# A change to a kernel

A Trainium2 kernel in raw Bass. Each change is traced through the code before it is run; then its result is given, and at the end why.

## The inputs

From the reference program:

~~~python
D_MODEL = 1024
BATCH = 1
SEQ = 2048
DEPTH = 1
D_CONV = D_MODEL
CONV_WIDTH = 3
HEAD_DIM = 64
N_HEADS = D_MODEL // HEAD_DIM
N_KV_HEADS = 2
GROUP = N_HEADS // N_KV_HEADS
D_ATTN = N_HEADS * HEAD_DIM
D_KV = N_KV_HEADS * HEAD_DIM
WINDOW = 128
BLOCK = WINDOW
ROPE_THETA = 10000.0
RMS_EPS = 1e-6
SPLITS = (D_CONV, D_CONV, D_CONV, D_CONV, D_ATTN, D_KV, D_KV, D_ATTN, D_MODEL, D_MODEL)
D_IN = int(sum(SPLITS))
SPLIT_IDX = [int(s) for s in np.cumsum(SPLITS)[:-1]]
kernel_name = "hybrid_shortconv_swa_sink_gated_merge"
_drawn_inputs = setup_inputs
def setup_inputs(seed: int = 0) -> dict:
    key = jax.random.key(seed)
    ks = jax.random.split(key, 10)
    f32 = jnp.float32
    x = jax.random.normal(ks[0], (BATCH, SEQ, D_MODEL), f32)
    g_pre = 1.0 + 0.05 * jax.random.normal(ks[1], (DEPTH, D_MODEL), f32)
    g_post = 1.0 + 0.05 * jax.random.normal(ks[2], (DEPTH, D_MODEL), f32)
    w_in = jax.random.normal(ks[3], (DEPTH, D_MODEL, D_IN), f32) * D_MODEL ** -0.5
    w_conv = jax.random.normal(ks[4], (DEPTH, CONV_WIDTH, D_CONV), f32) * CONV_WIDTH ** -0.5
    sinks = 0.5 * jax.random.normal(ks[5], (DEPTH, N_HEADS), f32)
    w_proj_conv = jax.random.normal(ks[6], (DEPTH, D_CONV, D_MODEL), f32) * D_CONV ** -0.5
    w_proj_attn = jax.random.normal(ks[7], (DEPTH, D_ATTN, D_MODEL), f32) * D_ATTN ** -0.5
    w_out = jax.random.normal(ks[8], (DEPTH, D_MODEL, D_MODEL), f32) * D_MODEL ** -0.5
    return {"x": x, "g_pre": g_pre, "g_post": g_post, "w_in": w_in, "w_conv": w_conv,
            "sinks": sinks, "w_proj_conv": w_proj_conv, "w_proj_attn": w_proj_attn, "w_out": w_out}
def setup_inputs(seed=0):
    import zlib
    import numpy as np
    out = dict(_drawn_inputs(seed))
    spreads = {}
    factors = {'sinks': 8.0}
    for name, (base, spread) in spreads.items():
        noise = np.random.default_rng([zlib.crc32(name.encode()), seed]).standard_normal(out[name].shape)
        drawn = base * np.exp(spread * noise) if base else spread * noise
        out[name] = __import__('jax').numpy.asarray(drawn.astype(out[name].dtype))
    for name, factor in factors.items():
        out[name] = (out[name] * factor).astype(out[name].dtype)
    return out
~~~

## The kernel

This version passes the check below. Parts that the changes do not touch are left out, as marked.

~~~python
from contextlib import ExitStack
import numpy as np
import concourse.bass as bass
from concourse import mybir
F32 = mybir.dt.float32
F32R = mybir.dt.float32r
ACT = mybir.ActivationFunctionType
ALU = mybir.AluOpType
P = 128
SEQ, D = 2048, 1024
KT = D // P
T = 512
NQ = SEQ // T
TT = T // P
HEADS, HD, KVH = 16, 64, 2
UNIT_HEADS = 4
GROUPS = HEADS // UNIT_HEADS
# ... lines 18 to 24 stand in the diff
def build(nc, x, wjobs, g_pre, g_post, w_conv, sinks, tables, masks, out):
    ctx = ExitStack()
    with ctx:
# ... lines 28 to 31 left out
        def sem(name):
            return ctx.enter_context(nc.semaphore(name))
# ... lines 34 to 36 left out
        m_hi = sbuf("m_hi", [P, KT, T], F32R)
        m_lo = sbuf("m_lo", [P, KT, T], F32R)
        za = sbuf("za", [P, KT, T])
        gates = sbuf("gates", [P, 2 * KT, T])
        ga, gb = gates[:, 0:KT, :], gates[:, KT:2 * KT, :]
# ... lines 42 to 49 left out
        ident = sbuf("ident", [P, P])
        gpre = sbuf("gpre", [P, D])
        taps = sbuf("taps", [P, KT, 3])
        sink = sbuf("sink", [P, HEADS])
        halo = sbuf("halo", [P, KT, 2])
# ... lines 55 to 62 left out
        mean = sbuf("mean", [P, 2 * TT])
        msq = sbuf("msq", [P, 2 * TT])
        rstd = sbuf("rstd", [P, 2 * TT])
# ... lines 66 to 71 stand in the diff
        c_u = work[:, 3 * T:4 * T + 2]
        xs = gpost = work[:, 0:D]
        v_raw = gb[:, 0, :]
        rot = [gb[:, 1 + i, :] for i in range(2)]
        qr = [gb[:, (3, 6)[i], :] for i in range(2)]
        silu_tmp = [gb[:, 4 + i, :] for i in range(2)]
# ... lines 78 to 83 stand in the diff
        s_ps = psum("s_ps", [P, UNIT_HEADS, 2 * P])
        t_ps = psum("t_ps", [P, KT, P])
        o_ps = psum("o_ps", [P, UNIT_HEADS, P])
        v_ps = psum("v_ps", [P, TT, KVH, HD])
# ... lines 88 to 93 stand in the diff
        w_loaded = [sem(f"w_loaded{i}") for i in range(2)]
        w_hi_ready = sem("w_hi_ready")
# ... lines 96 to 102 stand in the diff
        x_rstd = sem("x_rstd")
        x_normed = sem("x_normed")
        h_transposed = sem("h_transposed")
# ... lines 106 to 109 left out
        rot_ready = sem("rot_ready")
        rot_scaled = sem("rot_scaled")
        roped = sem("roped")
        rope_hi = sem("rope_hi")
        rope_lo = sem("rope_lo")
# ... lines 115 to 117 left out
        gate_sig = sem("gate_sig")
# ... lines 119 to 135 left out
        halo_in = sem("halo_in")
        tap_done = sem("tap_done")
        z_sig = sem("z_sig")
        ua_mixed = sem("ua_mixed")
        ua_hi_ready = sem("ua_hi_ready")
        ua_ready = sem("ua_ready")
# ... lines 142 to 145 left out
        tail_loaded = sem("tail_loaded")
        y_transposed = sem("y_transposed")
        y_mean = sem("y_mean")
        y_msq = sem("y_msq")
        y_rstd = sem("y_rstd")
# ... lines 151 to 177 stand in the diff
            sp.dma_start(sink[:, :], sinks.broadcast_to([P, HEADS])).then_inc(consts_loaded, 16)
            def load_pair(q, pair, nxt):
                for k in range(2):
                    sp.wait_ge(w_lo_ready, done(q, pair, k))
                    sp.dma_start(w_raw[:, k, :], wjobs[2 * nxt + k]).then_inc(w_loaded[k], 16)
            def loads(q, first, end):
                with sp.Fori(first, end) as pair:
                    load_pair(q, pair, pair + 1)
            def load_rope(q):
# ... lines 187 to 192 stand in the diff
                    with sp.Fori(0, TT) as t:
                        load_pair(q, YA + 2 * t, YA + 2 * t + 1)
                        sp.wait_ge(ua_ready, KT * (q + 1))
                        sp.wait_ge(h_transposed, TT * (q + 1) + t)
                        sp.dma_start(xs, x[bass.ds((q + 1) * T + t * P, P), :]).then_inc(xs_loaded, 16)
                        load_pair(q, YA + 2 * t + 1, YA + 2 * t + 2)
                    load_pair(q, Y, Y + 1)
                sp.wait_ge(m_ready, KT * (q + 1))
                if not last:
                    sp.wait_ge(h_transposed, TT * (q + 2))
                sp.dma_start(x_last, x[bass.ds(q * T, T), :].rearrange("(t p) d -> p t d", p=P)).then_inc(tail_loaded, 16)
# ... lines 204 to 211 stand in the diff
                quarter(q, False)
# ... lines 213 to 222 stand in the diff
                        pe.wait_ge(w_lo_ready, done(q, pair, k) - 1 + kt // (KT // 2))
                    if kt == KT - 1 and tiles is not None:
                        pe.wait_ge(tiles, per_quarter * (q + 1))
                    for n, (w, moving) in enumerate(((w_lo[k], hi), (w_hi[k], lo), (w_hi[k], hi))):
                        ins = nc.tensor.matmul(gemm[k][:, :], w[:, kt, :], moving[:, kt, :],
                                               start=kt == 0 and n == 0, stop=kt == KT - 1 and n == 2)
                    if kt % (KT // 2) == KT // 2 - 1:
                        ins.then_inc(half_job, 1)
            def jobs(q, first, end, *operand):
                with pe.Fori(first, end) as pair:
                    for k in range(2):
                        job(q, pair, k, *operand)
            h, m = (h_hi, h_lo), (m_hi, m_lo)
            ub = (qu[:, 0:HEADS:2, :], qu[:, 1:HEADS:2, :])
            def transpose_h(ready, src, dst, read=0):
                pe.wait_ge(x_normed, ready)
                if read:
                    pe.wait_ge(h_ready, read)
                for c in range(KT):
                    ins = nc.tensor.transpose(dst[:, c, :], src[:, c * P:(c + 1) * P], ident[:, :])
# ... lines 243 to 249 stand in the diff
                    for part in (1, 0):
                        ins = nc.tensor.matmul(s_ps[:, head, :], qu[:, UNIT_HEADS * g + head, b * P:(b + 1) * P],
                                               kk[:, g // 2, part, b * P:(b + 2) * P], start=part == 1, stop=part == 0)
                ins.then_inc(scores_ready, 1)
            def transpose_p(q, u):
                pe.wait_ge(probs_ready, unit(q, u))
                for part in range(2):
                    for head in range(UNIT_HEADS):
                        ins = nc.tensor.transpose(t_ps[:, UNIT_HEADS * part + head, :],
                                                  prob[u % 2][:, head, part * P:(part + 1) * P], ident[:, :])
                ins.then_inc(pt_ready, 1)
            def values(q, u):
# ... lines 262 to 267 left out
                for n in range(4):
                    part, pt = n // 2, (pt_lo, pt_hi)[n % 2][u % 2]
# ... lines 270 to 295 stand in the diff
                    else:
                        with pe.Fori(0, TT // 2) as i:
                            job(q, first + 2 * i, 0, *operand)
                            job(q, first + 2 * i, 1, *operand)
                            job(q, first + 2 * i + 1, 0, *operand)
# ... lines 301 to 319 stand in the diff
        @block.scalar
        def _(act):
            def copy(dst, src):
                return nc.scalar.activation(dst, src, ACT.Copy)
            def rotate(q, pair, k):
                act.wait_ge(half_job, done(q, pair, k))
                for a in range(4):
                    b = a ^ 1
                    ins = copy(rot[k][32 * b:32 * b + 32, :], gemm[k][32 * a:32 * a + 32, :])
                ins.then_inc(rot_ready, 1)
            def q_hi(q, n, k, head):
                act.wait_ge(roped, q * ROPED + n + 1)
                copy(qu[0:HD, head, :], qr[k][0:HD, :])
                copy(qu[HD:P, head + 1, :], qr[k][HD:P, :]).then_inc(rope_hi, 1)
            def exps(q, u, k):
                act.wait_ge(negmax_ready, unit(q, u))
                for head in range(UNIT_HEADS):
                    nc.scalar.activation(prob[k][:, head, :], prob[k][:, head, :], ACT.Exp,
                                         bias=negmax[:, k, head:head + 1], accum_out=rowsum[:, k, head:head + 1])
                nc.scalar.activation(sinkd[:, k, :], sinkd[:, k, :], ACT.Exp).then_inc(exp_done, 1)
            def split_p(q, u, k):
                act.wait_ge(pt_ready, unit(q, u))
                copy(pt_hi[k], t_flat.rearrange("p (a n) -> p a n", a=2)).then_inc(pt_hi_ready, 1)
            def move_o(q, u):
                act.wait_ge(o_ready, unit(q, u))
                copy(otmp[0:HD, :, :], o_ps[HD:P, 0:UNIT_HEADS:2, :])
                copy(otmp[HD:P, :, :], o_ps[0:HD, 1:UNIT_HEADS:2, :]).then_inc(o_moved, 1)
            def ub_hi(q, u, b, g):
                act.wait_ge(ub_gated, unit(q, u))
                copy(qu[:, UNIT_HEADS * g:UNIT_HEADS * (g + 1):2, bass.ds(b * P, P)], att[:, :, :])\
                    .then_inc(ub_hi_ready, 1)
            def merge_sigmoid(row):
                nc.scalar.activation(gates[:, row, :], gates[:, row, :], ACT.Sigmoid).then_inc(merge_sig, 1)
            def yb_hi(q, tile):
                act.wait_ge(merged, q * KT + tile + 1)
                act.wait_ge(half_job, done(q, YB, 0))
                copy(m_hi[:, tile, :], gb[:, tile, :]).then_inc(m_hi_ready, 1)
            def input_squares(n):
                act.wait_ge(xs_loaded, 16 * (n - TT + 1))
                act.wait_ge(h_ready, n)
                nc.scalar.activation(t_flat, xs, ACT.Square, scale=D ** -0.5, accum_out=mean[:, 0:1]).then_inc(x_mean, 1)
# ... lines 361 to 367 stand in the diff
                for g in range(KVH):
                    for half in range(2):
                        ins = copy(kk[HD * half:HD * (half + 1), g, 0, P:P + T], qr[0][HD * g:HD * (g + 1), :])
# ... lines 371 to 419 stand in the diff
                            merge_sigmoid(row + tile)
                            if evac:
                                yb_hi(q, tile)
                    else:
                        with act.Fori(0, TT // 2) as i:
                            n = TT * (q + 1) + (first - YA) // 2 + i
                            for k in range(4):
# ... lines 427 to 431 left out
                                if k == 2:
                                    input_hi(n, (first - YA) // 2 + i, t_ps[:, :, :])
                with act.Fori(0, KT // 2) as i:
# ... lines 435 to 454 stand in the diff
        @block.vector
        def _(dve):
            def mult(dst, a, b):
                return nc.vector.tensor_tensor(dst, a, b, ALU.mult)
            def minus(dst, a, b):
                return nc.vector.tensor_tensor(dst, a, b, ALU.subtract)
            def split_weights(loads, k):
                dve.wait_ge(w_loaded[k], 16 * loads)
                for half in range(2):
                    lo, hi = half * KT // 2, (half + 1) * KT // 2
# ... lines 465 to 467 left out
            def next_weights(q, pair, k):
                dve.wait_ge(half_job, done(q, pair, k))
                split_weights(freed(q, pair) + 1, k)
            def add_rope(q, pair, k, n):
                dve.wait_ge(rot_ready, q * ROPED + n + 1)
                mult(qr[k], gemm[k][:, :], rope[:, 0, :]).then_inc(bank_free[k], 1)
            def finish_rope(q, pair, k, n):
                dve.wait_ge(rot_scaled, q * ROPED + n + 1)
                dve.wait_ge(bank_free[k], freed(q, pair))
                nc.vector.tensor_add(qr[k], qr[k], rot[k]).then_inc(roped, 1)
            def q_lo(q, n, k, head):
                dve.wait_ge(rope_hi, q * ROPED + n + 1)
                minus(qu[HD:P, head, :], qr[k][0:HD, :], f32(qu[0:HD, head, :]))
                minus(qu[0:HD, head + 1, :], qr[k][HD:P, :], f32(qu[HD:P, head + 1, :])).then_inc(rope_lo, 1)
# ... lines 482 to 497 left out
            def denominators(q, u, k):
                dve.wait_ge(exp_done, unit(q, u))
                nc.vector.tensor_add(denom[:, k, :], rowsum[:, k, :], sinkd[:, k, :]).then_inc(denom_ready, 1)
                dve.wait_ge(denom_ready, unit(q, u))
                nc.vector.reciprocal(rden[:, k, :], denom[:, k, :]).then_inc(rden_ready, 1)
            def split_p(q, u, k):
                dve.wait_ge(pt_hi_ready, unit(q, u))
                minus(pt_lo[k], t_flat.rearrange("p (a n) -> p a n", a=2), f32(pt_hi[k])).then_inc(pt_lo_ready, 1)
# ... lines 506 to 514 left out
            def ub_lo(q, u, b, g):
                dve.wait_ge(ub_hi_ready, unit(q, u))
                row, cols = UNIT_HEADS * g, bass.ds(b * P, P)
                minus(qu[:, row + 1:row + UNIT_HEADS:2, cols], att[:, :, :], f32(qu[:, row:row + UNIT_HEADS:2, cols]))\
                    .then_inc(ub_ready, 1)
# ... lines 520 to 523 left out
            def input_lo(n, t, src):
                dve.wait_ge(h_hi_ready, n + 1)
                minus(h_lo[:, :, bass.ds(t * P, P)], src, f32(h_hi[:, :, bass.ds(t * P, P)])).then_inc(h_ready, 1)
            def merge_a(q, pair, k, tile):
                next_weights(q, pair, k)
                dve.wait_ge(merge_sig, 2 * KT * q + tile + 1)
                mult(ga[:, tile, :], gemm[k][:, :], ga[:, tile, :]).then_inc(bank_free[k], 1)
            def merge_b(q, pair, k, tile):
                next_weights(q, pair, k)
                dve.wait_ge(merge_sig, 2 * KT * q + KT + tile + 1)
                mult(gb[:, tile, :], gemm[k][:, :], gb[:, tile, :]).then_inc(bank_free[k], 1)
                dve.wait_ge(bank_free[k], freed(q, pair))
# ... lines 536 to 542 stand in the diff
                dve.wait_ge(rope_loaded, 16 * (q + 1))
                add_rope(q, KV, 0, 0)
                finish_rope(q, KV, 0, 0)
                next_weights(q, KV, 1)
                dve.wait_ge(rope_hi, q * ROPED + 1)
                for g in range(KVH):
                    own = slice(HD * g, HD * (g + 1))
                    for half in range(2):
# ... lines 551 to 631 stand in the diff
                            for k in range(2):
                                merge(q, first + i, k, 2 * i + k)
# ... lines 634 to 642 left out
                if last:
                    with dve.Fori(Y, PAIRS - 1) as pair:
                        for k in range(2):
                            next_weights(q, pair, k)
                else:
# ... lines 648 to 671 stand in the diff
        @block.gpsimd
        def _(pool):
            def split_weights(before, k):
                for half in range(2):
                    lo, hi = half * KT // 2, (half + 1) * KT // 2
                    pool.wait_ge(w_hi_ready, before + half + 1)
                    nc.gpsimd.tensor_tensor(w_lo[k][:, lo:hi, :],
                                            w_raw[:, k, lo * P:hi * P].rearrange("p (c n) -> p c n", n=P),
                                            f32(w_hi[k][:, lo:hi, :]), ALU.subtract).then_inc(w_lo_ready, 1)
            def next_weights(q, pair, k):
                split_weights(done(q, pair, k) + 2, k)
            def next_pairs(q, first, end):
                with pool.Fori(first, end) as pair:
                    for k in range(2):
                        next_weights(q, pair, k)
            def scale_rot(q, n, k):
                pool.wait_ge(rot_ready, q * ROPED + n + 1)
                nc.gpsimd.tensor_tensor(rot[k], rot[k], rope[:, 1, :], ALU.mult).then_inc(rot_scaled, 1)
            def normalise(q, u, k):
                pool.wait_ge(rden_ready, unit(q, u))
                nc.gpsimd.tensor_tensor(prob[k], prob[k],
                                        rden[:, k, :].unsqueeze(2).broadcast_to([P, UNIT_HEADS, 2 * P]),
                                        ALU.mult).then_inc(probs_ready, 1)
            def inverse_root(column, n, mean_sem, msq_sem, rstd_sem):
                cols = slice(column, column + 1)
                pool.wait_ge(mean_sem, n + 1)
# ... lines 698 to 726 stand in the diff
                    with pool.Fori(0, TT) as t:
                        next_weights(q, YA + 2 * t, 0)
                        inverse_root(0, TT * (q + 1) + t, x_mean, x_msq, x_rstd)
                        next_weights(q, YA + 2 * t, 1)
# ... lines 731 to 736 stand in the diff
            nc.gpsimd.memset(root_consts[:, 1:2], EPS).then_inc(root_consts_set, 1)
            pool.wait_ge(root_consts_set, 1)
            for t in range(TT):
# ... lines 740 to 745 stand in the diff
def weight_tiles(w_in, w_proj_conv, w_proj_attn, w_out):
# ... lines 747 to 753 stand in the diff
    w = np.concatenate(cols, axis=1)
    return np.ascontiguousarray(w.reshape(KT, P, JOBS, P).transpose(2, 1, 0, 3).reshape(JOBS, P, D))
# ... lines 756 to 785 left out
~~~

## The check

Each version is built for the chip and then run in the instruction-level simulator with its race detector on. The run must end, and the outputs must be finite and agree with the reference within bounds. A version can fail by a data race, a semaphore race, a deadlock, NaN or inf, wrong values, a read of memory that it has not written, or a refusal by the build. The simulator fills memory that was never written with NaN and refuses most reads of bytes that still belong to an earlier tile.

## Change 1, to the kernel above

~~~diff
--- before.py
+++ after.py
@@ -18,7 +18,7 @@
 UNITS = TT * GROUPS
 EPS = 1e-6
 MASKED = -1e30
-KV, ZA, Q, GATES, CONV, YA, YB, Y, PAIRS = 0, 1, 5, 9, 17, 33, 37, 41, 45
+KV, Q, ZA, GATES, CONV, YA, YB, Y, PAIRS = 0, 1, 5, 9, 17, 33, 37, 41, 45
 JOBS = 2 * PAIRS
 LEAD = 2
 ROPED = 1 + HEADS // 2
@@ -66,6 +66,8 @@
         root_consts = sbuf("root_consts", [P, 2])
         carrier = sbuf("carrier", [P, 1])
         work = sbuf("work", [P, 4 * T + 2])
+        def f32(ap):
+            return ap.bitcast(F32)
         prob = [work[:, i * 2 * T:(i + 1) * 2 * T].rearrange("p (h k) -> p h k", h=UNIT_HEADS)
                 for i in range(2)]
         c_in, c_y, c_gate = (work[:, i * T:(i + 1) * T] for i in range(3))
@@ -78,6 +80,8 @@
         def token_rows(tensor):
             return tensor.rearrange("p (t a) n -> p t (a n)", t=TT)
         x_first, x_last, y_out = token_rows(za[:, :, :]), token_rows(ga), token_rows(gb)
+        y_squares = m_lo[:, 0:2, :].rearrange("p a n -> p (a n)")
+        y_scaled_row = work[:, D:2 * D]
         pt_hi = [m_hi[:, 2 * i:2 * i + 2, :] for i in range(2)]
         pt_lo = [m_lo[:, 2 * i:2 * i + 2, :] for i in range(2)]
         gemm = [psum(f"gemm{i}", [P, T]) for i in range(2)]
@@ -88,6 +92,7 @@
         s_flat = s_ps[:, :, :].rearrange("p h k -> p (h k)")
         t_flat = t_ps[:, :, :].rearrange("p h k -> p (h k)")
         s_tiles = s_flat.rearrange("p (t k) -> p t k", k=P)
+        gain_loaded = sem("gain_loaded")
         consts_loaded = sem("consts_loaded")
         kv_zeroed = sem("kv_zeroed")
         root_consts_set = sem("root_consts_set")
@@ -96,7 +101,7 @@
         w_lo_ready = sem("w_lo_ready")
         half_job = sem("half_job")
         bank_free = [sem(f"bank_free{i}") for i in range(2)]
-        x_first_loaded = sem("x_first_loaded")
+        x_first_loaded = [sem(f"x_first_loaded{t}") for t in range(TT)]
         xs_loaded = sem("xs_loaded")
         x_mean = sem("x_mean")
         x_msq = sem("x_msq")
@@ -151,27 +156,30 @@
         y_scaled = sem("y_scaled")
         y_summed = sem("y_summed")
         out_stored = sem("out_stored")
-        N_CONSTS = 6 * 16
-        def f32(ap):
-            return ap.bitcast(F32)
+        N_CONSTS = 4 * 16
         def done(q, pair, k):
             return q * 2 * JOBS + pair * 4 + 2 * k + 2
         def freed(q, pair):
             return q * PAIRS + pair + 1
         def unit(q, u):
             return q * UNITS + u + 1
-        def slots(i):
+        def slots():
+            return ((s, s % 2) for s in range(-LEAD, 0))
+        def steps(i):
             last = isinstance(i, int)
-            for k in range(GROUPS):
-                yield k, not (last and k + 2 >= GROUPS), not (last and k + 1 >= GROUPS)
+            for g in range(GROUPS):
+                yield (g, GATES + 2 * i + (g + LEAD) // 2, not (last and g + LEAD >= GROUPS),
+                       not (last and g + 1 >= GROUPS))
         block = ctx.enter_context(nc.Block())
         @block.sync
         def _(sp):
-            sp.dma_start(x_first, x[0:T, :].rearrange("(t p) d -> p t d", p=P)).then_inc(x_first_loaded, 16)
+            for t in range(TT):
+                sp.dma_start(x_first[:, t, :], x[t * P:(t + 1) * P, :]).then_inc(x_first_loaded[t], 16)
+                if t == 0:
+                    sp.dma_start(gpre[:, :], g_pre.broadcast_to([P, D])).then_inc(gain_loaded, 16)
+                    sp.dma_start(ident[:, :], masks[:, 0:P]).then_inc(gain_loaded, 16)
             for k in range(2):
                 sp.dma_start(w_raw[:, k, :], wjobs[k]).then_inc(w_loaded[k], 16)
-            sp.dma_start(gpre[:, :], g_pre.broadcast_to([P, D])).then_inc(consts_loaded, 16)
-            sp.dma_start(ident[:, :], masks[:, 0:P]).then_inc(consts_loaded, 16)
             sp.dma_start(band[:, :, :], masks[:, P:3 * P].rearrange("p (a k) -> p a k", a=2)).then_inc(consts_loaded, 16)
             sp.dma_start(mask[:, :, :], masks[:, 3 * P:5 * P].rearrange("p (a k) -> p a k", a=2)).then_inc(consts_loaded, 16)
             sp.dma_start(taps[:, :, :], w_conv).then_inc(consts_loaded, 16)
@@ -187,6 +195,9 @@
                 sp.dma_start(rope[:, :, :], tables[q].rearrange("p (a t) -> p a t", a=2)).then_inc(rope_loaded, 16)
             def quarter(q, last):
                 loads(q, 0, YA)
+                if not last:
+                    sp.wait_ge(roped, (q + 1) * ROPED)
+                    load_rope(q + 1)
                 if last:
                     loads(q, YA, Y + 1)
                 else:
@@ -204,8 +215,6 @@
                 sp.dma_start(gpost, g_post.broadcast_to([P, D])).then_inc(tail_loaded, 16)
                 loads(q, Y + 1, PAIRS - 1)
                 if not last:
-                    sp.wait_ge(roped, (q + 1) * ROPED)
-                    load_rope(q + 1)
                     load_pair(q, PAIRS - 1, 0)
             load_rope(0)
             with sp.Fori(0, NQ - 1) as q:
@@ -213,10 +222,10 @@
             quarter(NQ - 1, True)
         @block.tensor
         def _(pe):
-            def job(q, pair, k, hi, lo, tiles=None, per_quarter=KT):
+            def job(q, pair, k, hi, lo, tiles=None, per_quarter=KT, first=False):
                 if tiles is not None:
                     pe.wait_ge(tiles, per_quarter * (q + 1) - 1)
-                if not isinstance(pair, int) or pair > KV:
+                if not first:
                     pe.wait_ge(bank_free[k], freed(q, pair) - 1)
                 for kt in range(KT):
                     if kt % (KT // 2) == 0:
@@ -243,7 +252,8 @@
                 ins.then_inc(h_transposed, 1)
             def scores(q, u):
                 b, g = divmod(u, GROUPS)
-                pe.wait_ge(rope_lo, q * ROPED + min(2 * g + 3, ROPED) if b == 0 else (q + 1) * ROPED)
+                if u == 0:
+                    pe.wait_ge(rope_lo, (q + 1) * ROPED)
                 if u > 0:
                     pe.wait_ge(scores_used, unit(q, u) - 1)
                 for head in range(UNIT_HEADS):
@@ -270,26 +280,39 @@
                     ins = nc.tensor.matmul(o_ps[:, :, :].rearrange("p h t -> p (h t)"), vv[:, b + part, g // 2, :],
                                            pt[:, part, :], start=n == 0, stop=n == 3)
                 ins.then_inc(o_ready, 1)
-            def quarter(q, last):
+            def transpose_y(n, t, dst):
+                for c in range(KT):
+                    ins = nc.tensor.transpose(dst[:, c, :], za[:, c, t * P:(t + 1) * P], ident[:, :])
+                ins.then_inc(y_transposed, 1)
+            def head(q, before):
                 pe.wait_ge(h_ready, TT * (q + 1))
-                job(q, KV, 0, *h)
-                job(q, KV, 1, *h)
-                jobs(q, ZA, ZA + 1, *h)
+                for k in range(2):
+                    job(q, KV, k, *h, first=before is None)
+                if before is None:
+                    jobs(q, Q, ZA, *h)
+                else:
+                    for t in range(TT):
+                        job(q, Q + t, 0, *h)
+                        if t > 0:
+                            pe.wait_ge(y_scaled, before * TT + t)
+                        transpose_y(before * TT + t, t, t_ps)
+                        job(q, Q + t, 1, *h)
                 pe.wait_ge(bank_free[1], freed(q, KV))
                 for b in range(TT):
                     ins = nc.tensor.transpose(v_ps[:, b, :, :].rearrange("p g d -> p (g d)"),
                                               v_raw[:, b * P:(b + 1) * P], ident[:, :])
                 ins.then_inc(v_transposed, 1)
-                jobs(q, ZA + 1, GATES - 1, *h)
+            def quarter(q, last):
+                jobs(q, ZA, GATES, *h)
                 for s in range(-LEAD, UNITS):
-                    if s + 2 < UNITS:
-                        scores(q, s + 2)
+                    if s + LEAD < UNITS:
+                        scores(q, s + LEAD)
+                    if s >= 0:
+                        values(q, s)
                     if 0 <= s + 1 < UNITS:
                         transpose_p(q, s + 1)
-                    if s >= 0:
-                        values(q, s)
-                    job(q, GATES + s // 2, s % 2, *h)
-                jobs(q, CONV, YA, *h)
+                    job(q, GATES + (s + LEAD) // 2, s % 2, *h)
+                jobs(q, CONV + 1, YA, *h)
                 for first, operand in ((YA, (*m, ua_ready)), (YB, (*ub, ub_ready, UNITS))):
                     if last:
                         jobs(q, first, first + KT // 2, *operand)
@@ -301,19 +324,19 @@
                             transpose_h(TT * (q + 1) + (first - YA) // 2 + i + 1, xs, t_ps)
                             job(q, first + 2 * i + 1, 1, *operand)
                 jobs(q, Y, PAIRS, *m, m_ready)
+                if not last:
+                    head(q + 1, q)
+                    return
+                for k in range(2):
+                    pe.wait_ge(bank_free[k], freed(q, PAIRS - 1))
                 for t in range(TT):
-                    if t == 0:
-                        for k in range(2):
-                            pe.wait_ge(bank_free[k], freed(q, PAIRS - 1))
                     if t >= 2:
                         pe.wait_ge(y_scaled, q * TT + t - 1)
-                    for c in range(KT):
-                        ins = nc.tensor.transpose((s_tiles, t_ps)[t % 2][:, c, :], za[:, c, t * P:(t + 1) * P],
-                                                  ident[:, :])
-                    ins.then_inc(y_transposed, 1)
-            pe.wait_ge(consts_loaded, N_CONSTS)
+                    transpose_y(q * TT + t, t, (s_tiles, t_ps)[t % 2])
+            pe.wait_ge(gain_loaded, 2 * 16)
             for t in range(TT):
                 transpose_h(t + 1, x_first[:, t, :], (t_ps, s_tiles)[t % 2], max(t - 1, 0))
+            head(0, None)
             with pe.Fori(0, NQ - 1) as q:
                 quarter(q, False)
             quarter(NQ - 1, True)
@@ -361,7 +384,14 @@
             def input_hi(n, t, src):
                 act.wait_ge(h_transposed, n + 1)
                 copy(h_hi[:, :, bass.ds(t * P, P)], src).then_inc(h_hi_ready, 1)
-            def quarter(q, last):
+            def squares_y(n, src, dst, column):
+                act.wait_ge(y_transposed, n + 1)
+                nc.scalar.activation(dst, src, ACT.Square, scale=D ** -0.5,
+                                     accum_out=mean[:, column:column + 1]).then_inc(y_mean, 1)
+            def store_y(n, row):
+                act.wait_ge(y_summed, n + 1)
+                act.dma_start(out[bass.ds(n * P, P), :], row).then_inc(out_stored, 16)
+            def head(q, before):
                 rotate(q, KV, 0)
                 act.wait_ge(roped, q * ROPED + 1)
                 act.wait_ge(kv_carried, q + 1)
@@ -371,49 +401,59 @@
                 ins.then_inc(rope_hi, 1)
                 act.wait_ge(half_job, done(q, KV, 1))
                 copy(v_raw, gemm[1][:, :]).then_inc(bank_free[1], 1)
-                def attention_gate(pair, k):
-                    act.wait_ge(half_job, done(q, pair, k))
-                    nc.scalar.activation(silu_tmp[k], gemm[k][:, :], ACT.Sigmoid).then_inc(gate_sig, 1)
-                for k in range(2):
-                    attention_gate(ZA, k)
+                with act.Fori(0, TT) as i:
+                    rotate(q, Q + i, 0)
+                    if before is not None:
+                        squares_y(before * TT + i, t_flat, y_squares, TT)
+                    q_hi(q, 1 + 2 * i, 0, 4 * i)
+                    rotate(q, Q + i, 1)
+                    q_hi(q, 2 + 2 * i, 1, 4 * i + 2)
+                    if before is not None:
+                        store_y(before * TT + i, x_last[:, i, :])
                 act.wait_ge(v_transposed, q + 1)
                 copy(vv[:, 1:1 + TT, :, 0:HD], v_ps[:, :, :, :]).then_inc(v_hi_ready, 1)
-                with act.Fori(ZA + 1, Q) as pair:
+            def conv_c(q, c):
+                act.wait_ge(half_job, done(q, CONV + 2 * c, 0))
+                copy(c_in, gemm[0][:, :]).then_inc(bank_free[0], 1)
+            def conv_gate(q, c):
+                act.wait_ge(half_job, done(q, CONV + 2 * c + 1, 1))
+                nc.scalar.activation(c_gate, gemm[1][:, :], ACT.Sigmoid).then_inc(z_sig, 1)
+                act.wait_ge(ua_mixed, q * KT + c + 1)
+                copy(m_hi[:, c, :], c_y).then_inc(ua_hi_ready, 1)
+            def quarter(q, last):
+                with act.Fori(ZA, GATES) as pair:
                     for k in range(2):
-                        attention_gate(pair, k)
-                with act.Fori(0, 3) as i:
-                    for k in range(2):
-                        rotate(q, Q + i, k)
-                    for k in range(2):
-                        q_hi(q, 1 + 2 * i + k, k, 4 * i + 2 * k)
-                for k in range(2):
-                    exps(q, k, k)
-                    if k == 1:
+                        act.wait_ge(half_job, done(q, pair, k))
+                        nc.scalar.activation(silu_tmp[k], gemm[k][:, :], ACT.Sigmoid).then_inc(gate_sig, 1)
+                def copy_gate(row, pair, k):
+                    act.wait_ge(half_job, done(q, pair, k))
+                    copy(gates[:, row, :], gemm[k][:, :]).then_inc(bank_free[k], 1)
+                for s, k in slots():
+                    if s == -1:
                         split_p(q, 0, 0)
-                    rotate(q, GATES - 1, k)
-                    q_hi(q, 7 + k, k, 12 + 2 * k)
+                    exps(q, s + LEAD, k)
+                    copy_gate(s + LEAD, GATES, k)
                 def attention_step(i):
-                    for k, more_scores, more_transposes in slots(i):
-                        u = GROUPS * i + k
+                    for g, pair, more_scores, more_transposes in steps(i):
+                        u, k = GROUPS * i + g, g % 2
+                        move_o(q, u)
                         if more_transposes:
-                            split_p(q, u + 1, (k + 1) % 2)
+                            split_p(q, u + 1, 1 - k)
                         if more_scores:
-                            exps(q, u + 2, k % 2)
-                        move_o(q, u)
-                        ub_hi(q, u, i, k)
-                        act.wait_ge(half_job, done(q, GATES + 2 * i + k // 2, k % 2))
-                        copy(gates[:, u, :], gemm[k % 2][:, :]).then_inc(bank_free[k % 2], 1)
+                            exps(q, u + LEAD, k)
+                        ub_hi(q, u, i, g)
+                        if more_scores:
+                            copy_gate(u + LEAD, pair, k)
+                        elif k == 0:
+                            conv_c(q, 0)
                 with act.Fori(0, TT - 1) as i:
                     attention_step(i)
                 attention_step(TT - 1)
-                with act.Fori(0, KT) as c:
-                    act.wait_ge(half_job, done(q, CONV + 2 * c, 0))
+                conv_gate(q, 0)
+                with act.Fori(1, KT) as c:
                     act.wait_ge(bank_free[1], freed(q, CONV + 2 * c - 1))
-                    copy(c_in, gemm[0][:, :]).then_inc(bank_free[0], 1)
-                    act.wait_ge(half_job, done(q, CONV + 2 * c + 1, 1))
-                    nc.scalar.activation(c_gate, gemm[1][:, :], ACT.Sigmoid).then_inc(z_sig, 1)
-                    act.wait_ge(ua_mixed, q * KT + c + 1)
-                    copy(m_hi[:, c, :], c_y).then_inc(ua_hi_ready, 1)
+                    conv_c(q, c)
+                    conv_gate(q, c)
                 for first, row, evac in ((YA, 0, False), (YB, KT, True)):
                     if last:
                         with act.Fori(0, KT) as tile:
@@ -435,20 +475,21 @@
                     for k in range(2):
                         act.wait_ge(half_job, done(q, Y + i, k))
                         copy(za[:, 2 * i + k, :], gemm[k][:, :]).then_inc(bank_free[k], 1)
-                for t in range(TT):
-                    act.wait_ge(y_transposed, q * TT + t + 1)
-                    nc.scalar.activation(y_out[:, t, :], (s_flat, t_flat)[t % 2], ACT.Square, scale=D ** -0.5,
-                                         accum_out=mean[:, TT + t:TT + t + 1]).then_inc(y_mean, 1)
-                for t in range(TT):
-                    act.wait_ge(y_summed, q * TT + t + 1)
-                    act.dma_start(out[bass.ds(q * T + t * P, P), :], y_out[:, t, :]).then_inc(out_stored, 16)
+                if not last:
+                    head(q + 1, q)
+                else:
+                    for t in range(TT):
+                        squares_y(q * TT + t, (s_flat, t_flat)[t % 2], y_out[:, t, :], TT + t)
+                    for t in range(TT):
+                        store_y(q * TT + t, y_out[:, t, :])
                 act.wait_ge(out_stored, (q + 1) * TT * 16)
-            act.wait_ge(x_first_loaded, 16)
             for t in range(TT):
+                act.wait_ge(x_first_loaded[t], 16)
                 nc.scalar.activation(y_out[:, t, :], x_first[:, t, :], ACT.Square, scale=D ** -0.5,
                                      accum_out=mean[:, t:t + 1]).then_inc(x_mean, 1)
             for t in range(TT):
                 input_hi(t, t, (t_ps, s_tiles)[t % 2][:, :, :])
+            head(0, None)
             with act.Fori(0, NQ - 1) as q:
                 quarter(q, False)
             quarter(NQ - 1, True)
@@ -536,7 +577,13 @@
                 nc.vector.tensor_add(gb[:, tile, :], gb[:, tile, :], ga[:, tile, :]).then_inc(merged, 1)
                 dve.wait_ge(m_hi_ready, q * KT + tile + 1)
                 minus(m_lo[:, tile, :], gb[:, tile, :], f32(m_hi[:, tile, :])).then_inc(m_ready, 1)
-            def quarter(q, last):
+            def finish_y(n, t, src, column, scaled, total):
+                dve.wait_ge(y_rstd, n + 1)
+                nc.vector.scalar_tensor_tensor(scaled, src, rstd[:, column:column + 1], gpost, ALU.mult, ALU.mult)\
+                    .then_inc(y_scaled, 1)
+                dve.wait_ge(y_scaled, n + 1)
+                nc.vector.tensor_add(total, scaled, x_last[:, t, :]).then_inc(y_summed, 1)
+            def head(q, before):
                 nc.vector.tensor_copy(kk[:, :, :, 0:P], f32(kk[:, :, :, T:T + P]))
                 nc.vector.tensor_copy(vv[:, 0, :, :], f32(vv[:, TT, :, :])).then_inc(kv_carried, 1)
                 next_weights(q, KV, 0)
@@ -551,81 +598,85 @@
                         ins = minus(kk[HD * half:HD * (half + 1), g, 1, P:P + T], qr[0][own, :],
                                     f32(kk[own, g, 0, P:P + T]))
                 ins.then_inc(rope_lo, 1)
-                def attention_gate(pair, k, n):
-                    next_weights(q, pair, k)
-                    dve.wait_ge(gate_sig, q * KT + n + 1)
-                    mult(za[:, n, :], gemm[k][:, :], silu_tmp[k]).then_inc(bank_free[k], 1)
-                for k in range(2):
-                    attention_gate(ZA, k, k)
+                with dve.Fori(0, TT) as i:
+                    next_weights(q, Q + i, 0)
+                    dve.wait_ge(rope_lo, q * ROPED + 1 + 2 * i)
+                    add_rope(q, Q + i, 0, 1 + 2 * i)
+                    finish_rope(q, Q + i, 0, 1 + 2 * i)
+                    if before is not None:
+                        dve.wait_ge(tail_loaded, 32 * (before + 1))
+                        finish_y(before * TT + i, i, t_flat, TT, y_scaled_row, x_last[:, i, :])
+                    q_lo(q, 1 + 2 * i, 0, 4 * i)
+                    next_weights(q, Q + i, 1)
+                    add_rope(q, Q + i, 1, 2 + 2 * i)
+                    finish_rope(q, Q + i, 1, 2 + 2 * i)
+                    q_lo(q, 2 + 2 * i, 1, 4 * i + 2)
                 dve.wait_ge(v_hi_ready, q + 1)
                 minus(vv[:, 1:1 + TT, :, HD:2 * HD], v_ps[:, :, :, :], f32(vv[:, 1:1 + TT, :, 0:HD]))\
                     .then_inc(v_ready, 1)
-                with dve.Fori(1, KT // 2) as i:
+            def conv_taps(q, c):
+                pair, tap = CONV + 2 * c, 3 * (q * KT + c)
+                nc.vector.tensor_copy(c_u[:, 0:2], halo[:, c, :]).then_inc(halo_in, 1)
+                dve.wait_ge(bank_free[0], freed(q, pair))
+                mult(c_u[:, 2:T + 2], gemm[1][:, :], c_in).then_inc(bank_free[1], 1)
+                dve.wait_ge(halo_in, q * KT + c + 1)
+                dve.wait_ge(bank_free[1], freed(q, pair))
+                nc.vector.tensor_scalar(c_y, c_u[:, 0:T], taps[:, c, 0:1], None, ALU.mult).then_inc(tap_done, 1)
+                nc.vector.tensor_copy(halo[:, c, :], c_u[:, T:T + 2])
+                dve.wait_ge(tap_done, tap + 1)
+                nc.vector.scalar_tensor_tensor(c_y, c_u[:, 1:T + 1], taps[:, c, 1:2], c_y, ALU.mult, ALU.add)\
+                    .then_inc(tap_done, 1)
+                dve.wait_ge(tap_done, tap + 2)
+                nc.vector.scalar_tensor_tensor(c_y, c_u[:, 2:T + 2], taps[:, c, 2:3], c_y, ALU.mult, ALU.add)\
+                    .then_inc(tap_done, 1)
+            def conv_gate(q, c):
+                pair = CONV + 2 * c + 1
+                next_weights(q, pair, 0)
+                dve.wait_ge(tap_done, 3 * (q * KT + c) + 3)
+                mult(c_y, gemm[0][:, :], c_y).then_inc(bank_free[0], 1)
+                next_weights(q, pair, 1)
+                dve.wait_ge(z_sig, q * KT + c + 1)
+                mult(c_gate, gemm[1][:, :], c_gate).then_inc(bank_free[1], 1)
+                dve.wait_ge(bank_free[1], freed(q, pair))
+                mult(c_y, c_y, c_gate).then_inc(ua_mixed, 1)
+                dve.wait_ge(ua_hi_ready, q * KT + c + 1)
+                minus(m_lo[:, c, :], c_y, f32(m_hi[:, c, :])).then_inc(ua_ready, 1)
+            def quarter(q, last):
+                with dve.Fori(0, KT // 2) as i:
                     for k in range(2):
-                        attention_gate(ZA + i, k, 2 * i + k)
-                with dve.Fori(0, 3) as i:
-                    next_weights(q, Q + i, 0)
-                    add_rope(q, Q + i, 0, 1 + 2 * i)
-                    finish_rope(q, Q + i, 0, 1 + 2 * i)
-                    next_weights(q, Q + i, 1)
-                    add_rope(q, Q + i, 1, 2 + 2 * i)
-                    q_lo(q, 1 + 2 * i, 0, 4 * i)
-                    finish_rope(q, Q + i, 1, 2 + 2 * i)
-                    q_lo(q, 2 + 2 * i, 1, 4 * i + 2)
-                for k in range(2):
-                    scale_scores(q, k, k, k)
-                    if k == 1:
+                        next_weights(q, ZA + i, k)
+                        dve.wait_ge(gate_sig, q * KT + 2 * i + k + 1)
+                        mult(za[:, 2 * i + k, :], gemm[k][:, :], silu_tmp[k]).then_inc(bank_free[k], 1)
+                for s, k in slots():
+                    scale_scores(q, s + LEAD, k, s + LEAD)
+                    if s == -1:
                         split_p(q, 0, 0)
-                    denominators(q, k, k)
-                    next_weights(q, GATES - 1, k)
-                    add_rope(q, GATES - 1, k, 7 + k)
-                    finish_rope(q, GATES - 1, k, 7 + k)
-                    q_lo(q, 7 + k, k, 12 + 2 * k)
+                    denominators(q, s + LEAD, k)
+                    next_weights(q, GATES, k)
                 def attention_step(i):
-                    for k, more_scores, more_transposes in slots(i):
-                        u = GROUPS * i + k
+                    for g, pair, more_scores, more_transposes in steps(i):
+                        u, k = GROUPS * i + g, g % 2
                         if more_scores:
-                            scale_scores(q, u + 2, k % 2, (k + 2) % GROUPS)
-                            if k == 1:
+                            scale_scores(q, u + LEAD, k, (g + LEAD) % GROUPS)
+                            if g + LEAD == GROUPS - 1:
                                 nc.vector.tensor_copy(mask[:, 0, :], band[:, 0, :]).then_inc(mask_full, 1)
+                        gate_o(q, u, i, g)
                         if more_transposes:
-                            split_p(q, u + 1, (k + 1) % 2)
-                        gate_o(q, u, i, k)
+                            split_p(q, u + 1, 1 - k)
                         if more_scores:
-                            denominators(q, u + 2, k % 2)
-                        ub_lo(q, u, i, k)
-                        next_weights(q, GATES + 2 * i + k // 2, k % 2)
+                            denominators(q, u + LEAD, k)
+                        ub_lo(q, u, i, g)
+                        next_weights(q, pair, k)
                 with dve.Fori(0, TT - 1) as i:
                     attention_step(i)
                 attention_step(TT - 1)
-                with dve.Fori(0, KT) as c:
-                    pair = CONV + 2 * c
-                    tap = 3 * (q * KT + c)
-                    next_weights(q, pair, 0)
-                    nc.vector.tensor_copy(c_u[:, 0:2], halo[:, c, :]).then_inc(halo_in, 1)
-                    next_weights(q, pair, 1)
-                    dve.wait_ge(bank_free[0], freed(q, pair))
-                    mult(c_u[:, 2:T + 2], gemm[1][:, :], c_in).then_inc(bank_free[1], 1)
-                    dve.wait_ge(halo_in, q * KT + c + 1)
-                    dve.wait_ge(bank_free[1], freed(q, pair))
-                    nc.vector.tensor_scalar(c_y, c_u[:, 0:T], taps[:, c, 0:1], None, ALU.mult).then_inc(tap_done, 1)
-                    nc.vector.tensor_copy(halo[:, c, :], c_u[:, T:T + 2])
-                    dve.wait_ge(tap_done, tap + 1)
-                    nc.vector.scalar_tensor_tensor(c_y, c_u[:, 1:T + 1], taps[:, c, 1:2], c_y, ALU.mult, ALU.add)\
-                        .then_inc(tap_done, 1)
-                    dve.wait_ge(tap_done, tap + 2)
-                    nc.vector.scalar_tensor_tensor(c_y, c_u[:, 2:T + 2], taps[:, c, 2:3], c_y, ALU.mult, ALU.add)\
-                        .then_inc(tap_done, 1)
-                    next_weights(q, pair + 1, 0)
-                    dve.wait_ge(tap_done, tap + 3)
-                    mult(c_y, gemm[0][:, :], c_y).then_inc(bank_free[0], 1)
-                    next_weights(q, pair + 1, 1)
-                    dve.wait_ge(z_sig, q * KT + c + 1)
-                    mult(c_gate, gemm[1][:, :], c_gate).then_inc(bank_free[1], 1)
-                    dve.wait_ge(bank_free[1], freed(q, pair + 1))
-                    mult(c_y, c_y, c_gate).then_inc(ua_mixed, 1)
-                    dve.wait_ge(ua_hi_ready, q * KT + c + 1)
-                    minus(m_lo[:, c, :], c_y, f32(m_hi[:, c, :])).then_inc(ua_ready, 1)
+                conv_taps(q, 0)
+                conv_gate(q, 0)
+                with dve.Fori(1, KT) as c:
+                    for k in range(2):
+                        next_weights(q, CONV + 2 * c, k)
+                    conv_taps(q, c)
+                    conv_gate(q, c)
                 for first, merge in ((YA, merge_a), (YB, merge_b)):
                     if last:
                         with dve.Fori(0, KT // 2) as i:
@@ -648,24 +699,25 @@
                     with dve.Fori(Y, PAIRS) as pair:
                         for k in range(2):
                             next_weights(q, pair, k)
+                if not last:
+                    head(q + 1, q)
+                    return
                 dve.wait_ge(tail_loaded, 32 * (q + 1))
                 for t in range(TT):
-                    dve.wait_ge(y_rstd, q * TT + t + 1)
-                    nc.vector.scalar_tensor_tensor(y_out[:, t, :], (s_flat, t_flat)[t % 2], rstd[:, TT + t:TT + t + 1],
-                                                   gpost, ALU.mult, ALU.mult).then_inc(y_scaled, 1)
-                    dve.wait_ge(y_scaled, q * TT + t + 1)
-                    nc.vector.tensor_add(y_out[:, t, :], y_out[:, t, :], x_last[:, t, :]).then_inc(y_summed, 1)
+                    finish_y(q * TT + t, t, (s_flat, t_flat)[t % 2], TT + t, y_out[:, t, :], y_out[:, t, :])
             nc.vector.memset(halo[:, :, :], 0.0)
             for k in range(2):
                 split_weights(1, k)
             nc.vector.memset(kk[:, :, :, :].bitcast(F32), 0.0)
             nc.vector.memset(vv[:, :, :, :].bitcast(F32), 0.0).then_inc(kv_zeroed, 1)
-            dve.wait_ge(consts_loaded, N_CONSTS)
+            dve.wait_ge(gain_loaded, 2 * 16)
             for t in range(TT):
                 norm_input(t, x_first[:, t, :], t)
             for t in range(TT):
                 input_lo(t, t, (t_ps, s_tiles)[t % 2][:, :, :])
             dve.wait_ge(kv_zeroed, 1)
+            dve.wait_ge(consts_loaded, N_CONSTS)
+            head(0, None)
             with dve.Fori(0, NQ - 1) as q:
                 quarter(q, False)
             quarter(NQ - 1, True)
@@ -698,29 +750,32 @@
                 nc.gpsimd.tensor_tensor(msq[:, cols], mean[:, cols], root_consts[:, 1:2], ALU.add).then_inc(msq_sem, 1)
                 pool.wait_ge(msq_sem, n + 1)
                 nc.gpsimd.tensor_tensor(rstd[:, cols], msq[:, cols], root_consts[:, 0:1], ALU.pow).then_inc(rstd_sem, 1)
-            def quarter(q, last):
+            def head(q, before):
                 next_weights(q, KV, 0)
                 pool.wait_ge(rope_loaded, 16 * (q + 1))
                 scale_rot(q, 0, 0)
                 next_weights(q, KV, 1)
-                next_pairs(q, ZA, Q)
-                with pool.Fori(0, 3) as i:
-                    for k in range(2):
-                        next_weights(q, Q + i, k)
-                        scale_rot(q, 1 + 2 * i + k, k)
-                for k in range(2):
-                    normalise(q, k, k)
-                    next_weights(q, GATES - 1, k)
-                    scale_rot(q, 7 + k, k)
+                with pool.Fori(0, TT) as i:
+                    next_weights(q, Q + i, 0)
+                    scale_rot(q, 1 + 2 * i, 0)
+                    if before is not None:
+                        inverse_root(TT, before * TT + i, y_mean, y_msq, y_rstd)
+                    next_weights(q, Q + i, 1)
+                    scale_rot(q, 2 + 2 * i, 1)
+            def quarter(q, last):
+                next_pairs(q, ZA, GATES)
+                for s, k in slots():
+                    normalise(q, s + LEAD, k)
+                    next_weights(q, GATES, k)
                 def attention_step(i):
-                    for k, more_scores, _ in slots(i):
+                    for g, pair, more_scores, _ in steps(i):
                         if more_scores:
-                            normalise(q, GROUPS * i + k + 2, k % 2)
-                        next_weights(q, GATES + 2 * i + k // 2, k % 2)
+                            normalise(q, GROUPS * i + g + LEAD, g % 2)
+                        next_weights(q, pair, g % 2)
                 with pool.Fori(0, TT - 1) as i:
                     attention_step(i)
                 attention_step(TT - 1)
-                next_pairs(q, CONV, YA)
+                next_pairs(q, CONV + 1, YA)
                 if last:
                     next_pairs(q, YA, PAIRS - 1)
                 else:
@@ -731,6 +786,8 @@
                         next_weights(q, YA + 2 * t + 1, 0)
                         next_weights(q, YA + 2 * t + 1, 1)
                     next_pairs(q, Y, PAIRS)
+                    head(q + 1, q)
+                    return
                 for t in range(TT):
                     inverse_root(TT + t, q * TT + t, y_mean, y_msq, y_rstd)
             nc.gpsimd.memset(root_consts[:, 0:1], -0.5)
@@ -740,6 +797,7 @@
                 inverse_root(t, t, x_mean, x_msq, x_rstd)
             for k in range(2):
                 split_weights(2 * k, k)
+            head(0, None)
             with pool.Fori(0, NQ - 1) as q:
                 quarter(q, False)
             quarter(NQ - 1, True)
@@ -747,7 +805,7 @@
     widths = (D, D, D, D, D, KVH * HD, KVH * HD, D, D, D)
     ends = np.cumsum(widths)
     xc, bg, cg, zc, q, k, v, za, ga, gb = (w_in[:, e - w:e] for e, w in zip(ends, widths))
-    cols = [k, v, za, q, ga, gb]
+    cols = [k, v, q, za, ga, gb]
     for c in range(KT):
         cols += [m[:, c * P:(c + 1) * P] for m in (cg, xc, bg, zc)]
     cols += [w_proj_conv, w_proj_attn, w_out]
~~~

### Trace

**Step 1. The hunks in order.**
- Pair order becomes KV 0, Q 1..4, ZA 5..8, then GATES 9. `f32` moves up.
- New views: `y_squares` (`m_lo` rows 0-1) and `y_scaled_row` (`work[:, 1024:2048]`).
- `gain_loaded` is new, `x_first_loaded` becomes four semaphores, and `N_CONSTS` is 4*16. `slots` and `steps` are rewritten.
- SP: the start order changes, and `load_rope(q+1)` moves ahead of the YA loads.
- PE: `first` flag, one `rope_lo` wait, `transpose_y`, `head`, `values` before `transpose_p`, and jobs two steps ahead.
- ACT, DVE, Pool: `head(q+1, q)` absorbs the y normalisation. `copy_gate` runs the gate copies two steps ahead, and `conv_c(q, 0)` moves into attention.
- `weight_tiles`: q goes before za.

**Step 2. Start-up constants.** `gain_loaded` collects gpre and ident, 32, and PE and DVE wait for `2 * 16`. The `consts_loaded` transfers left are band, mask, taps and sink, 4*16 = 64, which matches. DVE waits for them before `head(0, None)`. ACT and Pool never waited on it before either, and the inputs of ACT's `exps` and Pool's `normalise` arrive through DVE semaphores. The squares wait on `x_first_loaded[t]`, and DVE reaches a row through `x_rstd`. All closed by full counts.

**Step 3. Job order and weight slots.** In attention, job number j = s+2 runs 0..17. Its pair is `GATES + (s + LEAD) // 2`, its bank `s % 2`.
- s=-2 gives pair 9 bank 0. s=-1 gives pair 9 bank 1. s=13 gives pair 16 bank 1. s=14 and 15 give pair 17 (CONV), banks 0 and 1.
- `steps`: u = 4i+g and pair 9+2i+(g+2)//2. For i=3, g=2 that is 17. For i=1, g=1 (u=5, j=7) it is 12 = 9+7//2.
- DVE and Pool each do 2+16 `next_weights` here. DVE continues with CONV+1 in `conv_gate`, Pool with `next_pairs(q, CONV + 1, YA)`. The order k=0, k=1 never breaks, so `done` = 180q+4·pair+2k+2 stays true.
- `cols = [k, v, q, za, ga, gb]` fits KV, Q, ZA, GATES. Row `s + LEAD` = j is the row `copy_gate` fills.

**Step 4. Can head(q+1) deadlock?** PE runs job(Q+t,0), then for t>0 waits `y_scaled` ≥ 4·before+t, then transposes, then job(Q+t,1).
- t=0: no wait. ACT has `rotate` and then `squares_y`. Pool does next_weights, scale_rot and `inverse_root`. DVE does add_rope and finish_rope, neither of which needs y, then `finish_y`, incrementing y_scaled to 4·before+1.
- t=1: job(Q+1,0) needs bank 0, released by add_rope(Q,0), which precedes finish_y. The wait for 4·before+1 is met.
- t=3: wants +3, which finish_y(2) supplies.
- `store_y` needs y_summed, which DVE gives before `q_lo(q, 1+2i)`. `tail_loaded` is issued by SP once `m_ready` is complete, independently of the head. No cycle exists.

**Step 5. Are t_ps and za protected in the head?** PE waits `h_ready, TT*(q+2)`, so the input tiles have left t_ps. za is complete: job(KV,1) waits `bank_free[1]` ≥ freed(q+1,KV)-1 = 45(q+1) = freed(q,44), and bank 0 has the same wait. The next za write is DVE's gate product, queued after all four `finish_y`. The first `transpose_p` into t_ps comes after the `rope_lo` wait in `scores(q, 0)`, which follows the last finish_y.

**Step 6. Single column TT and shared rows.** Could ACT overwrite `mean[:, 4:5]` too early? squares_y(i+1) needs y_transposed(i+1). That needs y_scaled(i), hence y_rstd(i), hence Pool's read. msq and rstd follow the same chain. `y_squares` overwrites m_lo rows 0-1, read by the Y matmuls. ACT waits for `y_transposed`, issued after them, and the Trainium skill's TensorE page says matmuls complete in program order. The later DVE write of pt_lo[0] is behind y_rstd. `y_scaled_row` ends at column 2048 of 2050. Its write is followed by `dve.wait_ge(y_scaled, n + 1)` before the add. gpost is columns 0..1023, disjoint from it.

**Step 7. Output rows in ga.** The sum goes into `x_last[:, i, :]`, and ACT stores it after y_summed. Does anything overwrite ga during the DMA? The first writer is `copy_gate(0, ...)` on ACT, after `act.wait_ge(out_stored, (q + 1) * TT * 16)`. That count is the full total of all stores, so sharing the semaphore is sound. The scratch in gb (v_raw, rot, qr, silu) no longer meets y_out except in the last quarter, after its last use.

**Step 8. Rope and q/k.** SP waits `roped` ≥ 9(q+1). finish_rope follows both rope readers, since it waits `rot_scaled` and its own mult's `bank_free`. In the Q loop, `rope_lo` ≥ 9q+1+2i equals the increments already made: i=0 gives KV's 1, and i=3 gives 7. rot[k] is rewritten only after ACT waited on roped. qu's YB readers finished before the Y jobs and so before half_job of Q.

**Step 9. Attention reorder.** transpose_p(u+1) overwrites t_ps. Has split_p(u) read it? DVE's order is split_p(u), then denominators(u+1), then Pool's probs_ready, which `transpose_p` waits on; the slots do the same at u=0. For u=15, denominators(15) runs at step 13 after split_p(14). ACT's move_o(u) waits on values(u), issued ahead of transpose_p(u+1). DVE gate_o(u) needs o_moved, already issued; pt_lo(u) comes from the previous step. No circular wait appears. The start of `values` is left out. A wait there for the preceding gate or move is already satisfied by the previous step. pt[(u+1)%2] is rewritten only after o_ready(u), which covers values(u-1).

**Step 10. Early conv_c.** At u=14 ACT writes `c_in` = columns 0..511, in prob[0]. split_p(15) just waited pt_ready for unit 15, so transpose_p(14) is finished. DVE writes c_y and c_u after unit 15. m_hi row 0 is written after move_o(15). For c=0 the dropped `bank_free[1]` wait protected a previous c_in reader, and none is pending. For c≥1 it remains. The product waits on bank_free[0] at freed(q,CONV), and half_job for bank 1 came through next_weights at u=15.

**Step 11. v path.** `v_raw` is copied before the Q loop, and PE's transposes now follow Q. ACT and DVE wait on v_transposed and v_hi_ready after their own Q loops, in matching order. copy_gate row 8 overwrites v_raw only after ACT saw v_transposed.

**Step 12. Legality.** `finish_y` has one PSUM tensor, an SBUF tensor and a [P,1] scalar. The new ACT reads are from PSUM, and Pool touches only SBUF. The dynamic slices of SBUF tensors index free dimensions, not partitions.

**Step 13. Weighing.** No fault was met. The riskiest new access is the in-place sum in ga with its DMA still in flight when the next gate copies begin. ACT's out_stored wait at the quarter's end closes it. Next is the single t_ps slot, closed by y_scaled. The forecast is a pass, with small doubt from the omitted lines.

Verdict before the run: it passes the check (chance of passing: 88 in 100).

### Result

The version passed the check.

## Why change 1 passed

A near version failed with a data race:

~~~text
RaceCondition: Single-core race (core 0)
WRITE(gates) without proper synchronization with prior op READ(gates) which is DVE instruction #25, but this WRITE is only synchronized with DVE instructions through #21.
Prior Instruction I-5086 : DVE TensorTensor out=[dt.float32r@kk_set+164608:[[2560, 64], [1, 512]]] in=[dt.float32@gates_set+5632:[[8192, 64], [1, 512]], dt.float32@kk_set+128:[[2560, 64], [1, 512]]] op=AluOpType.subtract 
[cut]
~~~

From that version to this one:

~~~diff
--- before.py
+++ after.py
@@ -599,11 +599,11 @@
                                     f32(kk[own, g, 0, P:P + T]))
                 ins.then_inc(rope_lo, 1)
-                if before is not None:
-                    dve.wait_ge(tail_loaded, 32 * (before + 1))
                 with dve.Fori(0, TT) as i:
                     next_weights(q, Q + i, 0)
+                    dve.wait_ge(rope_lo, q * ROPED + 1 + 2 * i)
                     add_rope(q, Q + i, 0, 1 + 2 * i)
                     finish_rope(q, Q + i, 0, 1 + 2 * i)
                     if before is not None:
+                        dve.wait_ge(tail_loaded, 32 * (before + 1))
                         finish_y(before * TT + i, i, t_flat, TT, y_scaled_row, x_last[:, i, :])
                     q_lo(q, 1 + 2 * i, 0, 4 * i)
~~~

The easiest place to break is `qr[0]`, which is row 3 of `gb`, or row 11 of `gates`. After the reorder, Q follows KV directly. DVE's `kk` subtractions read `qr[0]`, and `add_rope(q, Q + i, 0, ...)` soon overwrites it on the same engine.

The near version's message names a read of `gates_set+5632`, and 11*512 = 5632. Its output, `kk_set+164608`, is partition 64, column 768. That is the subtraction with g=0, half=1. The message says the write was ordered only after DVE instruction #21, while the read is #25. The part shown does not print the write; in the code the first later write to that row is `mult(qr[k], gemm[k][:, :], rope[:, 0, :])` on the first trip.

The rule follows from the message and the code: DVE program order alone does not order the read before the overwrite. The programming model's "Same-engine waits: Often required" agrees.

The added `dve.wait_ge(rope_lo, q * ROPED + 1 + 2 * i)` supplies the order. At i=0 it covers the four KV subtractions, whose last one increments `rope_lo`. At i=1 to 3 it asks for 3, 5 and 7 above 9q, so both `q_lo` readers of `qr[0]` and `qr[1]` are done. The `tail_loaded` wait moved into the loop keeps its bound and plays no part in this read.

In the original kernel the ZA jobs stood between these two accesses.

The trace in hindsight. The forecast was right, but the trace closed the real risk only in part. Step 8 recounted the deciding wait correctly ("i=0 gives KV's 1, and i=3 gives 7"). It showed that the wait can be met, not that it keeps `add_rope` from overwriting `qr` under unfinished reads. Step 13 named the output sum in `ga` as riskiest instead.

Step 7 is false in "no longer meets y_out except in the last quarter": the start-up squares also write `y_out[:, t, :]`, in `gb`, before `head(0, None)` puts its scratch there.

Step 2 on `x_rstd` and step 9 on the start of `values` rested on left-out lines. The pass settles those doubts for the simulator only; the chip was not run.

To carry over. When a reorder brings a scratch buffer's last reads next to its next overwrite on the same engine, find the semaphore wait or the explicit drain that orders that pair. For a wait, checking that its count can be reached is only half of the check.
